# A change to a kernel

A Trainium2 kernel in raw Bass. Each change is traced through the code before it is run; then its result is given, and at the end why.

## The inputs

From the reference program:

~~~python
D_MODEL = 1024
BATCH = 1
SEQ = 256
DEPTH = 2
DEC_BATCH = 8
DEC_SEQ = 8
PAST_LEN = 256
PAGE_SIZE = 128
N_EVEN = (DEPTH + 1) // 2
N_ODD = DEPTH // 2
MOBA_HEADS = 8
MOBA_HEAD_DIM = 64
MOBA_BLOCK = 256
MOBA_TOPK = 3
QUERY_BLOCK = 128
ROPE_THETA = 10000.0
HG_HEADS = 4
HG_DK = 128
HG_DV = 128
HG_CHUNK = 64
LRU_WIDTH = D_MODEL
LRU_HEADS = 4
LRU_BLOCK = LRU_WIDTH // LRU_HEADS
CONV_WIDTH = 4
LRU_C = 8.0
N_GROUPS = 4
EXPERTS_PER_GROUP = 4
N_EXPERTS = N_GROUPS * EXPERTS_PER_GROUP
EXPERT_TOPK = 2
EXPERT_FF = D_MODEL // 2
NORM_EPS = 1e-6
MOBA_WIDTH = MOBA_HEADS * MOBA_HEAD_DIM
HG_KEY_WIDTH = HG_HEADS * HG_DK
HG_VAL_WIDTH = HG_HEADS * HG_DV
EVEN_SPLITS = (MOBA_WIDTH, 2 * MOBA_WIDTH, 3 * MOBA_WIDTH,
               3 * MOBA_WIDTH + HG_KEY_WIDTH,
               3 * MOBA_WIDTH + 2 * HG_KEY_WIDTH,
               3 * MOBA_WIDTH + 2 * HG_KEY_WIDTH + HG_VAL_WIDTH)
EVEN_IN_WIDTH = 3 * MOBA_WIDTH + 2 * HG_KEY_WIDTH + 2 * HG_VAL_WIDTH
~~~

The reference program's inputs, by name, type and shape:

~~~text
x_prompt: float32 [1, 256, 1024]
x_sample: float32 [8, 8, 1024]
c_prompt: float32 [1, 1024]
c_sample: float32 [8, 1024]
cache_k: float32 [1, 20, 128, 8, 64]
cache_v: float32 [1, 20, 128, 8, 64]
state_hgrn: float32 [1, 8, 4, 128, 128]
state_conv: float32 [1, 8, 3, 1024]
state_lru: float32 [1, 8, 1024]
page_table: int32 [8, 2]
ada_w: float32 [2, 1024, 6144]
ada_b: float32 [2, 6144]
norm_mix: float32 [2, 1024]
norm_ffn: float32 [2, 1024]
norm_final: float32 [1024]
w_in_even: float32 [1, 1024, 3584]
w_out_even: float32 [1, 1024, 1024]
hg_lower_bounds: float32 [2, 512]
hg_norm_w: float32 [1, 128]
w_in_odd: float32 [1, 1024, 2048]
conv_w: float32 [1, 4, 1024]
conv_b: float32 [1, 1024]
lru_wa: float32 [1, 4, 256, 256]
lru_ba: float32 [1, 1024]
lru_wx: float32 [1, 4, 256, 256]
lru_bx: float32 [1, 1024]
lru_lambda: float32 [1, 1024]
w_out_odd: float32 [1, 1024, 1024]
router_group_w: float32 [2, 1024, 4]
router_group_b: float32 [2, 4]
router_expert_w: float32 [2, 1024, 16]
router_expert_b: float32 [2, 16]
moe_w1: float32 [2, 16, 1024, 512]
moe_w3: float32 [2, 16, 1024, 512]
moe_w2: float32 [2, 16, 512, 1024]
~~~

## The kernel

This version passes the check below. Parts that the changes do not touch are left out, as marked.

~~~python
from contextlib import ExitStack
import numpy as np
import concourse.bass as bass
from concourse import mybir
P = 128
D = 1024
DT = D // P
NP_TOK, NS_SEQ, S_LEN = 256, 8, 8
NS_TOK = NS_SEQ * S_LEN
T = NP_TOK + NS_TOK
NSEQ = 1 + NS_SEQ
TT = 3
TROWS = (128, 128, 64)
HEADS, DH = 8, 64
PAIRS = HEADS // 2
HG = 4
CH = 8
NCHUNK = T // CH
PAGE = 128
PAST_PAGES = 2
GROUPS, EPG = 4, 4
NE = GROUPS * EPG
FF = 512
FT = FF // P
CONV = 4
N_PHYS = 20
EPS = 1e-6
SCALE = DH ** -0.5
FAR = -1e30
WIN = 72
SLOTS = 128
NOWHERE = 1000.0
PIECE = 4096
RING = 4
ADA_PIECES = 12
ADA_LAGS = 2
ADA_BESIDE = (1, 1, 1, 1, 1, 1, 0, 0, 0, 0)
ADA_HEADS = ADA_PIECES - ADA_LAGS - sum(ADA_BESIDE)
AT_ADA = 0
AT_EVEN = ADA_PIECES
AT_ADA1 = AT_EVEN + 4
AT_QKV = AT_ADA1 + ADA_PIECES - ADA_HEADS
AT_ADA_LATE = AT_QKV + 3
AT_EVEN_OUT = AT_ADA_LATE + ADA_HEADS
AT_MOE = (AT_EVEN_OUT + 2, AT_EVEN_OUT + 2 + 3 * NE + 7)
AT_ODD = AT_MOE[0] + 3 * NE
AT_LRU = AT_ODD + 4
AT_ODD_OUT = AT_LRU + 1
N_PIECES = AT_MOE[1] + 3 * NE
W1, W3, W2 = (0, 2, 5, 8), (1, 4, 7, 10), (3, 6, 9, 11)
assert AT_ODD_OUT + 2 == AT_MOE[1] and N_PIECES % RING == 0 and ADA_PIECES % RING == 0
C_ADAB = 0
C_NMIX = C_ADAB + 96
C_NFFN = C_NMIX + 16
C_NFIN = C_NFFN + 16
C_LB = C_NFIN + 8
C_HGW = C_LB + 8
C_CONVW = C_HGW + 1
C_CONVB = C_CONVW + 32
C_BA = C_CONVB + 8
C_BX = C_BA + 8
C_LAM = C_BX + 8
N_COLS = C_LAM + 8
K_ID = 0
K_COS = K_ID + P
K_SIN = K_COS + TT * DH
K_MP = K_SIN + TT * DH
K_MS = K_MP + 384
K_CM = K_MS + 256
K_RANK = K_CM + 4
K_EPS = K_RANK + 4
K_TRI = K_EPS + 1
K_IOTA = K_TRI + P
K_SGN = K_IOTA + P
K_OFF = K_SGN + NE
N_CONST = K_OFF + NE
ALU = mybir.AluOpType
ACT = mybir.ActivationFunctionType
F32 = mybir.dt.float32
BF16 = mybir.dt.bfloat16
AX = mybir.AxisListType.X
class Chain:
    def __init__(self, eng, sem):
        self.eng, self.sem, self.n, self.it, self.per = eng, sem, 0, None, 0
    def enter(self, it, per):
        self.it, self.per, self.start = it, per, self.n
    def leave(self, trips):
        assert self.n - self.start == self.per, (self.n - self.start, self.per)
        self.n, self.it = self.start + self.per * trips, None
    def __call__(self, ins):
        ins.then_inc(self.sem, 1)
        self.n += 1
        self.eng.wait_ge(self.sem, self.n if self.it is None else self.it * self.per + self.n)
def build(nc, I, O):
    ctx = ExitStack()
    with ctx:
        sems = {}
        def sem(name):
            if name not in sems:
                sems[name] = ctx.enter_context(nc.semaphore(name))
            return sems[name]
        def sb(name, *shape, dt=F32):
            return ctx.enter_context(nc.sbuf_tensor(name, list(shape), dt))
# ... lines 104 to 121 left out
        SCR = 24064
        scr = sb("scr", P, SCR)
        banks = ctx.enter_context(nc.psum_tensor("banks", [P, 8, 512], F32))
        ps = [banks[:, b, :] for b in range(8)]
        sadd = sb("sadd", P, 2, NS_TOK)
        def carve(at, *shape):
            n = int(np.prod(shape))
            assert at + n <= SCR, (at, n)
            v = scr[:, at:at + n]
            if len(shape) == 1:
                return v
            names = "abcd"[:len(shape)]
            return v.rearrange(f"p ({' '.join(names)}) -> p {' '.join(names)}",
                               **{c: s for c, s in zip(names, shape)})
        ident = const[:, K_ID:K_ID + P]
        B = HG * T
# ... lines 138 to 147 left out
        S_END = carve(12 * B, NSEQ, HG, P)
        S_ST = carve(12 * B + NSEQ * 512, 8, HG, P)
# ... lines 150 to 156 left out
        QX = carve(7168, PAIRS, NS_SEQ, 64)
        KV = [carve(at, 2, 2, 512) for at in (9216, 11264, 12 * B, 12 * B + 2048)]
# ... lines 159 to 161 left out
        assert 14912 <= 12 * B
        rt1 = carve(12 * B + NSEQ * 512, 512)
        rt2 = carve(12 * B + NSEQ * 512 + 512, 512)
        mixT = tmp
        mrow0 = carve(0, 1024)[0:NSEQ].rearrange("p (b n) -> p b n", b=2)
        mrow1 = tmp[0:NSEQ, 0:4, :].rearrange("p m t -> p (m t)")[:, 0:1024].rearrange("p (b n) -> p b n", b=2)
        mrow2 = carve(12 * B + NSEQ * 512 + 1024, 1024)[0:NSEQ].rearrange("p (b n) -> p b n", b=2)
        def mrow(j):
            return (mrow0 if j < ADA_PIECES else mrow1 if j < 2 * ADA_PIECES - ADA_HEADS else mrow2)[:, j % 2, :]
        def ada_bank(j):
            return (j % 2, 2) if j < ADA_PIECES else (4, 5) if j < 2 * ADA_PIECES - ADA_HEADS else (6, 7)
        gT = carve(0, DT, T)
        recP = carve(2560, DT, NP_TOK + 3)
        recS = carve(4632, DT, NS_SEQ, S_LEN + 3)
        hist = carve(21120, DT, NS_SEQ, 3)
        xc = carve(5336, DT, T)
        rT = carve(7896, DT, T)
        iT = carve(10456, DT, T)
        aT = carve(13016, DT, T)
        t1 = carve(15576, DT, T)
        hs = carve(18136, DT, T)
        lsp = carve(20696, 6, DT)
        lru0 = carve(20760, DT, NS_SEQ)
        ends = carve(20824, DT, NSEQ)
        cst = carve(20900, DT, NSEQ, 3)
        lg = carve(0, TT, 20)
        rt = carve(64, TT, 96)
        comb = carve(352, TT, NE + 4)
        slot = carve(412, TT, NE + 4)
        sel = carve(472, TT, NE)
        fits = carve(520, 16)
        yacc = carve(4840, DT, T)
        cdiag = carve(600, TT, P)
        cb = carve(1000, 2, T)
        sig = carve(1640, 2, T)
        act = carve(2280, 2, FT, T)
        pick = carve(600, TT * 4 * WIN // 2).bitcast(BF16)\
            .rearrange("p (t e n) -> p t e n", t=TT, e=4)
        spread = carve(1464, 2, TT, SLOTS)
        now = carve(2232, 2, TT, 4)
        back = carve(2256, T)
        sg = carve(2576, 2, FT, WIN)
        utok = carve(7400, TT, D)
        uparts = carve(15848, 3 * TT * D // 2).bitcast(BF16).rearrange("p (i t n) -> p i t n", i=3, t=TT)
        acts = carve(10472, 4, FT, SLOTS)
        xe = carve(12520, DT, 4, WIN)
        ye = carve(14824, 2, 512)
        def shift(s):
            l, w = s // 2, s % 2
            return mods[:, l, 24 * w:24 * w + 8, :]
        def gate(s):
            l, w = s // 2, s % 2
            return mods[:, l, 24 * w + 16:24 * w + 24, :]
        block = ctx.enter_context(nc.Block())
        @block.sync
        def _(sp):
            for s in range(RING):
                sp.dma_start(ring[s][:, :], I["w"][s, :, :]).then_inc(sem(f"piece_in{s}"), 16)
            with sp.Fori(1, N_PIECES // RING) as r:
                for s in range(RING):
                    sp.wait_ge(sem(f"piece_used{s}"), r)
                    sp.dma_start(ring[s][:, :], I["w"][r * RING + s, :, :]).then_inc(sem(f"piece_in{s}"), 16)
        @block.gpsimd
        def _(pool):
            pool.dma_start(pages[:, :], I["pages"]).then_inc(sem("pages_in"), 16)
            pool.memset(ones[:, :], 1.0).then_inc(sem("ones_ready"), 1)
            pool.wait_ge(sem("hgrn_done"), 1)
            pool.dma_start(O["hgrn"], S_END).then_inc(sem("hgrn_stored"), 16)
            pool.wait_ge(sem("pages_in"), 16)
            for b in range(NS_SEQ):
                if b == 2:
                    pool.wait_ge(sem("hgrn_stored"), 16)
                if b >= 4:
                    pool.wait_ge(sem("spv_used"), b - 3)
                for g in range(PAST_PAGES):
                    pg = pool.value_load(pages[0:1, 2 * b + g:2 * b + g + 1], min_val=0, max_val=N_PHYS - 1)
                    for i, src in enumerate((I["kT"], I["v"])):
                        pool.dma_start(KV[b % 4][:, i, g, :], src[bass.ds(pg, 1), :, :].rearrange("o p n -> p (o n)"))\
                            .then_inc(sem(f"past_in{b % 4}"), 16)
                if b == 3:
                    for n, (name, src) in enumerate((("k", ktk), ("v", vtok))):
                        pool.wait_ge(sem("qkv_ev"), 6 + 3 * n)
                        pool.dma_start(O[name][0:256, :].rearrange("(t p) n -> p t n", p=P), src[:, 0:2, :])\
                            .then_inc(sem("kv_stored"), 16)
                        pool.dma_start(O[name][256:T, :], src[0:64, 2, :]).then_inc(sem("kv_stored"), 16)
            def zero(l):
                pool.wait_ge(sem("u_ready"), 2 * l + 2)
                pool.memset(yacc, 0.0).then_inc(sem("zeroed"), 1)
                pool.memset(acts, 0.0).then_inc(sem("zeroed"), 1)
            psteps = Chain(pool, sem("pool_step"))
            def split(l):
                for t, r in enumerate(TROWS):
                    u = utok[0:r, t, :]
                    pool.wait_ge(sem("utok_ev"), 6 * l + 2 * t + 2)
                    psteps(pool.tensor_tensor(u, u, uparts[0:r, 0, t, :], ALU.subtract))
                    psteps(pool.tensor_copy(uparts[0:r, 1, t, :], u))
                    psteps(pool.tensor_tensor(u, u, uparts[0:r, 1, t, :], ALU.subtract))
                    pool.tensor_copy(uparts[0:r, 2, t, :], u).then_inc(sem("utok_split"), 1)
            pool.wait_ge(sem("kv_stored"), 64)
            zero(0)
            split(0)
            pool.wait_ge(sem("h_ready"), 2)
            pool.dma_start(hist, I["convT"]).then_inc(sem("hist_in"), 16)
            pool.dma_start(lru0, I["lruT"]).then_inc(sem("hist_in"), 16)
            pool.wait_ge(sem("ends_ready"), 1)
            pool.dma_start(O["lruT"], ends).then_inc(sem("ends_stored"), 16)
            pool.dma_start(O["convT"], cst).then_inc(sem("ends_stored"), 16)
            zero(1)
            split(1)
            pool.wait_ge(sem("hgrn_stored"), 16)
            pool.wait_ge(sem("ends_stored"), 32)
        @block.scalar
        def _(e):
            def loads(*which):
                for name, dst in which:
                    e.dma_start(dst, I[name]).then_inc(sem(f"{name}_in"), 16)
            loads(("cT", cT[:, :, :]), ("const", const[:, :]), ("cols", cols[:, :]), ("xT", hT[:, :, :]))
            def norm(n):
                if n == 0:
                    e.wait_ge(sem("xT_in"), 16)
                    e.wait_ge(sem("const_in"), 16)
                else:
                    e.wait_ge(sem("h_ready"), n)
                for c in range(2):
                    e.activation(tmp[:, 4 * c:4 * c + 4, :], hT[:, 4 * c:4 * c + 4, :], ACT.Square)\
                        .then_inc(sem("sq_ready"), 1)
                e.wait_ge(sem("sumsq_ready"), n + 1)
                e.activation(stat[:, 0:2], ps[7][:, 0:2], ACT.Sqrt, bias=const[:, K_EPS:K_EPS + 1], scale=1.0 / D)\
                    .then_inc(sem("rms_ready"), 1)
                e.activation(stat[0:64, 2:3], ps[7][0:64, 2:3], ACT.Sqrt, bias=const[0:64, K_EPS:K_EPS + 1],
                             scale=1.0 / D).then_inc(sem("rms_ready"), 1)
            def router(l):
                for n, (dst, src) in enumerate(((rt[:, :, 4:8], rt[:, :, 0:4]), (rt[:, :, 41:42], rt[:, :, 40:41]))):
                    e.wait_ge(sem("rexp_in"), 2 * l + n + 1)
                    e.activation(dst, src, ACT.Exp).then_inc(sem("rexp_out"), 1)
            def dense(l):
                def expert(n, it=None):
                    for f in range(FT):
                        k = n * FT + f
                        base = 0 if it is None else it * (4 * FT)
                        e.wait_ge(sem(f"h1_ps{l}"), base + k + 1)
                        if it is not None or k >= 2:
                            e.wait_ge(sem(f"h13_used{l}"), base + k - 1)
                        e.activation(sig[:, f % 2, :], ps[2 * (f % 2)][:, 0:T], ACT.Sigmoid)\
                            .then_inc(sem(f"sg_ready{l}"), 1)
# ... lines 307 to 311 left out
            def routed(l):
                def four(it=None):
                    def k(x, per):
                        return x if it is None else it * per + x
                    for d in range(DT):
                        e.wait_ge(sem(f"xe_ps{l}"), k(d + 1, DT))
                        e.copy(xe[:, d, :, :], ps[5 + d % 2][:, 0:4 * WIN].rearrange("p (e n) -> p e n", e=4))\
                            .then_inc(sem(f"xe_ev{l}"), 1)
                    for n in range(4):
                        e.wait_ge(sem(f"h1_ps{l}"), k(n + 1, 4))
                        if it is not None or n >= 2:
                            e.wait_ge(sem(f"act_in{l}"), k(n - 1, 4))
                        e.activation(sg[:, n % 2, :, :], ps[2 + n % 2][:, 0:FT * WIN].rearrange("p (f n) -> p f n", f=FT),
                                     ACT.Sigmoid).then_inc(sem(f"sg_ready{l}"), 1)
                        if n >= 2:
                            e.wait_ge(sem(f"ye_ps{l}"), k(n - 1, 2))
                            e.copy(ye[:, 1, :], ps[6][:, :]).then_inc(sem(f"ye_eva{l}"), 1)
# ... lines 329 to 331 left out
            def experts(l):
                for n in range(6):
                    t, d0 = n // 2, 512 * (n % 2)
                    e.wait_ge(sem("utok_ps"), 6 * l + n + 1)
                    e.copy(uparts[0:TROWS[t], 0, t, d0:d0 + 512], ps[n % 4][0:TROWS[t], :])
                    e.copy(utok[0:TROWS[t], t, d0:d0 + 512], ps[n % 4][0:TROWS[t], :]).then_inc(sem("utok_ev"), 1)
                router(l)
                e.wait_ge(sem("over_ready"), l + 1)
                over = e.value_load(over_i[0:1, 0:1], min_val=0, max_val=T)
                with e.If(over > 0):
                    dense(l)
                with e.Else():
                    routed(l)
            def ada_row(j, trips=None):
                k = 0 if trips is None else trips * RING
                e.wait_ge(sem("ada_ps"), k + j + 1)
                if trips is not None or j >= 2:
                    e.wait_ge(sem("ada_turned"), k + j - 1)
                e.copy(mrow(j), ps[ada_bank(j)[0]][0:NSEQ, :]).then_inc(sem("ada_row"), 1)
# ... lines 351 to 372 left out
            for h in range(HEADS):
                if 1 <= h <= ADA_HEADS:
                    ada_row(2 * ADA_PIECES - ADA_HEADS + h - 1)
                e.wait_ge(sem("pmax_ready"), h + 1)
                for q, (lo, hi) in enumerate(((0, 128), (128, 384))):
                    e.activation(sc[:, h % 2, lo:hi], sc[:, h % 2, lo:hi], ACT.Exp, bias=sm[:, h % 2, q:q + 1],
                                 accum_out=sm[:, h % 2, 4 + q:5 + q]).then_inc(sem("pexp_ready"), 1)
# ... lines 380 to 408 left out
        def _(pe):
            mm = pe.matmul
            def piece(n, rounds=None):
                v = 16 * (n // RING + 1)
                pe.wait_ge(sem(f"piece_in{n % RING}"), v if rounds is None else rounds * 16 + v)
            gone = []
            def used(n):
                gone.append(n % RING)
            def group(out, pairs, first=True, final=True):
                for i, (a, b) in enumerate(pairs):
                    last = mm(out, a, b, start=(first and i == 0), stop=(final and i == len(pairs) - 1))
                    if gone and i < len(pairs) - 1:
                        last.then_inc(sem(f"piece_used{gone.pop(0)}"), 1)
                return last
            def norm(n):
                for c in range(2):
                    pe.wait_ge(sem("sq_ready"), 2 * n + c + 1)
                for t, rows in enumerate(TROWS):
                    last = group(ps[7][0:rows, t:t + 1],
                                 [(tmp[:, k, P * t:P * t + rows], ones[:, 0:1]) for k in range(DT)])
                last.then_inc(sem("sumsq_ready"), 1)
                pe.wait_ge(sem("rdiag_ready"), n + 1)
                for t, rows in enumerate(TROWS):
                    last = mm(ps[6][:, P * t:P * t + rows], ones[0:rows, :], diag[0:rows, t, 0:rows],
                              start=True, stop=True)
                last.then_inc(sem("rstd_ready"), 1)
            def project(at, src, name, n0=0, src_tiles=DT):
                piece(at)
                for m in range(4):
                    n = n0 + m
                    if n >= 4:
                        pe.wait_ge(sem(f"{name}_ev"), n - 3)
                    last = group(ps[n % 4][:, 0:T],
                                 [(w8[at % RING][:, k, P * m:P * m + P], src[:, k, :]) for k in range(DT)])
                    last.then_inc(sem(f"{name}_ps"), 1)
                used(at)
            pe.wait_ge(sem("cT_in"), 16)
            def ada_product(j, at, trips=None):
                k = 0 if trips is None else trips * RING
                bank = ps[ada_bank(j)[0]]
                piece(at, trips)
                if j >= ADA_PIECES:
                    pe.wait_ge(sem("ada_row"), j)
                elif trips is not None or j >= 2:
                    pe.wait_ge(sem("ada_row"), k + j - 1)
                group(bank[0:NSEQ, :], [(cT[:, kk, :], w8[at % RING][:, kk, :]) for kk in range(DT)])\
                    .then_inc(sem("ada_ps"), 1)
                used(at)
            def ada_turn(j, trips=None):
                k = 0 if trips is None else trips * RING
                pe.wait_ge(sem("ada_row"), k + j + 1)
                if trips is not None or j >= 1:
                    pe.wait_ge(sem("ada_ev"), k + j)
                bank = ps[ada_bank(j)[1]]
                for m in range(4):
                    last = mm(bank[:, NSEQ * m:NSEQ * m + NSEQ], mrow(j)[:, P * m:P * m + P],
                              ident[0:NSEQ, 0:NSEQ], start=True, stop=True)
                last.then_inc(sem("ada_turned"), 1)
# ... lines 467 to 484 left out
            for d in range(CH):
                if d == 1:
                    pe.wait_ge(sem("ada_row"), ADA_PIECES + 1)
                X = (xlag, xlag2)[d % 2]
# ... lines 489 to 496 left out
            def turn(t, which=(0, 1)):
                rows = TROWS[t]
                if t == 0:
                    pe.wait_ge(sem("ktil_ready"), 1)
                for n in which:
                    src = (suf, prj[:, 8:12, :])[n]
                    if 2 * t + n >= 1:
                        pe.wait_ge(sem("turn_ev"), 2 * t + n)
                    for h in range(HG):
                        last = pe.transpose(ps[7][0:rows, P * h:P * h + P], src[:, h, P * t:P * t + rows], ident)
                    last.then_inc(sem("turn_ps"), 1)
# ... lines 508 to 522 left out
            def outputs(G):
                if G < 8:
                    pe.wait_ge(sem("chain"), 2 * G + 2)
                if G >= 1:
                    pe.wait_ge(sem("inter_ev"), G)
                for c in range(4):
                    j = 4 * G + c
                    for h in range(HG):
                        S = S_ST[:, j % 8, h, :] if G < 8 else S_END[:, j - 31, h, :]
                        last = mm(ps[6][:, 32 * h + 8 * c:32 * h + 8 * c + 8], S, prj[:, h, 8 * j:8 * j + 8],
                                  start=True, stop=True)
                last.then_inc(sem("inter_ps"), 1)
# ... lines 535 to 559 left out
            pe.wait_ge(sem("osq_ready"), 1)
            for t, rows in enumerate(TROWS):
                for h in range(HG):
                    last = mm(ps[7][0:rows, 4 * t + h:4 * t + h + 1], tlag[:, h, P * t:P * t + rows], ones[:, 0:1],
# ... lines 564 to 566 left out
            for h in range(HG):
                for t, rows in enumerate(TROWS):
                    last = mm(ps[h][:, P * t:P * t + rows], ones[0:rows, :], odiag[0:rows, t, h, 0:rows],
                              start=True, stop=True)
# ... lines 571 to 573 left out
            for i in range(3):
                piece(AT_QKV + i)
                for t, rows in enumerate(TROWS):
                    if n >= 6:
                        pe.wait_ge(sem("qkv_ev"), n - 5)
# ... lines 579 to 583 left out
            for src in (qtok, ktk):
                for t, rows in enumerate(TROWS):
                    pe.wait_ge(sem("qkv_ev"), max(n - 5, 6))
                    for p in range(PAIRS):
# ... lines 588 to 593 left out
            def prompt_scores(h):
                p, e = h // 2, 64 * (h % 2)
                if h >= 2:
                    pe.wait_ge(sem("pmask_done"), h - 1)
                o = ps[h % 2]
                mm(o[:, 0:128], qT[e:e + 64, p, 0:128], kTn[e:e + 64, p, 0:128], start=True, stop=True)
                mm(o[:, 128:384], qT[e:e + 64, p, 128:256], kTn[e:e + 64, p, 0:256], start=True, stop=True)\
                    .then_inc(sem("pscore_ps"), 1)
# ... lines 602 to 664 left out
            def project_out(at, src, name):
                for i in range(2):
                    project(at + i, src, name, 4 * i)
            pe.wait_ge(sem("spv_ev"), 4)
            project_out(AT_EVEN_OUT, mixT, "res0")
            def router(l):
                pe.wait_ge(sem("u_ready"), 2 * l + 2)
                if l == 0:
                    pe.wait_ge(sem("rw_in"), 16)
                    pe.wait_ge(sem("rb_in"), 16)
                for t, rows in enumerate(TROWS):
                    last = group(ps[5][0:rows, 20 * t:20 * t + 20],
                                 [(uT[:, k, P * t:P * t + rows], rw[:, l, k, :]) for k in range(DT)]
                                 + [(ones[0:1, 0:rows], rb[0:1, l, :])])
                last.then_inc(sem("logits_ps"), 1)
            def dense(l):
                def expert(n, it=None):
                    at1, at3, at2 = (AT_MOE[l] + w[n] for w in (W1, W3, W2))
                    r3 = None if it is None else it * 3
                    def k(v, per):
                        return v if it is None else it * (4 * per) + v
                    pe.wait_ge(sem(f"cdiag_ready{l}"), k(n + 1, 1))
                    for t, rows in enumerate(TROWS):
                        last = mm(ps[7][:, P * t:P * t + rows], ones[0:rows, :], cdiag[0:rows, t, 0:rows],
                                  start=True, stop=True)
# ... lines 690 to 692 left out
                    for f in range(FT):
                        g = FT * n + f
                        if it is not None or g >= 2:
                            pe.wait_ge(sem(f"h13_used{l}"), k(g - 1, FT))
                        for i, at in enumerate((at1, at3)):
                            w = w8[at % RING]
                            last = group(ps[2 * (f % 2) + i][:, 0:T],
# ... lines 700 to 705 left out
                    for m in range(DT):
                        g = DT * n + m
                        if it is not None or g >= 3:
                            pe.wait_ge(sem(f"out_ev{l}"), k(g - 2, DT))
                        last = group(ps[4 + m % 3][:, 0:T],
                                     [(w4[at2 % RING][:, f, P * m:P * m + P], act[:, n % 2, f, :]) for f in range(FT)])
                        last.then_inc(sem(f"out_ps{l}"), 1)
                    used(at2)
                for n in range(4):
                    expert(n)
                with pe.Fori(1, 4) as it:
                    for n in range(4):
                        expert(n, it)
                group(ps[7][:, 0:1], [(ones[:, :], ones[:, 0:1])] * 2)
            def slots(l):
                for n in range(6):
                    t, d0 = n // 2, 4 * (n % 2)
                    rows = TROWS[t]
                    if n >= 4:
                        pe.wait_ge(sem("utok_ev"), 6 * l + n - 3)
                    for d in range(4):
                        last = pe.transpose(ps[n % 4][0:rows, P * d:P * d + P], uT[:, d0 + d, P * t:P * t + rows], ident)
                    last.then_inc(sem("utok_ps"), 1)
                pe.wait_ge(sem("sel_ready"), l + 1)
                tri = const[:, K_TRI:K_TRI + P]
                for t, rows in enumerate(TROWS):
                    group(ps[6][0:rows, NE * t:NE * t + NE],
                          [(ones[:, 0:rows], sel[:, i, :]) for i in range(t)] + [(tri[0:rows, 0:rows], sel[0:rows, t, :])])
                group(ps[6][:, 64:64 + NE], [(ones[0:r, :], sel[0:r, t, :]) for t, r in enumerate(TROWS)])\
                    .then_inc(sem("pos_ps"), 1)
            def routed(l):
                def four(it=None):
                    def k(x, per):
                        return x if it is None else it * per + x
                    later = it is not None
                    r3 = it * 3 if later else None
                    at1, at3, at2 = ([AT_MOE[l] + x for x in w] for w in (W1, W3, W2))
                    pe.wait_ge(sem(f"pick_ready{l}"), k(1, 1))
                    if not later:
                        pe.wait_ge(sem("utok_split"), TT * (l + 1))
                    for d in range(DT):
                        if later or d >= 2:
                            pe.wait_ge(sem(f"xe_ev{l}"), k(d - 1, DT))
                        last = group(ps[5 + d % 2][:, 0:4 * WIN].rearrange("p (e n) -> p e n", e=4),
                                     [(uparts[0:r, i, t, P * d:P * d + P], pick[0:r, t, :, :])
                                      for t, r in enumerate(TROWS) for i in range(3)])
                        last.then_inc(sem(f"xe_ps{l}"), 1)
                    pe.wait_ge(sem(f"xe_ev{l}"), k(DT, DT))
                    def hidden(e, at, bank, name):
                        piece(at, r3)
                        if name == "h1" and (later or e >= 2):
                            pe.wait_ge(sem(f"act_in{l}"), k(e - 1, 4))
                        if name == "h3" and (later or e >= 1):
                            pe.wait_ge(sem(f"act_in{l}"), k(e, 4))
                        for f in range(FT):
                            last = group(ps[bank][:, WIN * f:WIN * f + WIN],
                                         [(w8[at % RING][:, kk, P * f:P * f + P], xe[:, kk, e, :]) for kk in range(DT)])
                        last.then_inc(sem(f"{name}_ps{l}"), 1)
                        used(at)
                    def outputs_of(e):
                        at, pair = at2[e], e // 2
                        piece(at, r3)
                        if e % 2 == 0 and (later or pair >= 1):
                            pe.wait_ge(sem(f"ye_evv{l}"), k(pair, 2))
                            pe.wait_ge(sem(f"ye_eva{l}"), k(pair, 2))
                        pe.wait_ge(sem(f"act_in{l}"), k(e + 1, 4))
                        for half in range(2):
                            last = group(ps[5 + half], [(acts[:, e, f, :], w4[at % RING][:, f, 512 * half:512 * half + 512])
                                                        for f in range(FT)], first=(e % 2 == 0), final=(e % 2 == 1))
                        if e % 2:
                            last.then_inc(sem(f"ye_ps{l}"), 1)
                        used(at)
                    def scatter(pair):
                        pe.wait_ge(sem(f"spread_ready{l}"), k(pair + 1, 2))
                        if later or pair >= 1:
                            pe.wait_ge(sem(f"out_ev{l}"), k(8 * pair - 2, 16))
                        for t, r in enumerate(TROWS):
                            last = group(ps[1][:, P * t:P * t + r], [(spread[0:r, i, t, :], ident[0:r, 0:r]) for i in range(2)])
                        last.then_inc(sem(f"back_ps{l}"), 1)
                        pe.wait_ge(sem(f"ye_evv{l}"), k(pair + 1, 2))
                        pe.wait_ge(sem(f"ye_eva{l}"), k(pair + 1, 2))
                        pe.wait_ge(sem(f"back_ev{l}"), k(pair + 1, 2))
                        for d in range(DT):
                            if d >= 3:
                                pe.wait_ge(sem(f"out_ev{l}"), k(8 * pair + d - 2, 16))
                            elif d < 2 and (later or pair >= 1):
                                pe.wait_ge(sem(f"out_ev{l}"), k(8 * pair + d - 1, 16))
                            mm(ps[(7, 0, 1)[d % 3]][:, 0:T], ye[:, d // 4, P * (d % 4):P * (d % 4) + P], back,
# ... lines 794 to 811 left out
            def experts(l):
                slots(l)
                pe.wait_ge(sem("over_ready"), l + 1)
                over = pe.value_load(over_i[0:1, 0:1], min_val=0, max_val=T)
                before = list(gone)
                with pe.If(over > 0):
                    dense(l)
                after = list(gone)
                gone[:] = before
                with pe.Else():
                    routed(l)
                assert gone == after
            norm(1)
            router(0)
# ... lines 826 to 845 left out
            norm(4)
            assert not gone
        @block.vector
        def _(v):
            step = Chain(v, sem("v_step"))
            tt, ts, stt, cp = v.tensor_tensor, v.tensor_scalar, v.scalar_tensor_tensor, v.tensor_copy
            MUL, ADD, SUB, MAX, MIN, EQ, GE = ALU.mult, ALU.add, ALU.subtract, ALU.max, ALU.min, ALU.is_equal, ALU.is_ge
            def over(ap, n, axis=2):
                s = list(ap.shape)
                return ap.unsqueeze(axis).broadcast_to(s[:axis] + [n] + s[axis:])
            def bt(x):
                return x.rearrange("p (b t) -> p b t", t=S_LEN)
            def bt3(x):
                return x.rearrange("p m (b t) -> p m b t", t=S_LEN)
            def norm_roots(n):
                v.wait_ge(sem("rms_ready"), 2 * n + 2)
                step(v.reciprocal(stat[:, 4:6], stat[:, 0:2]))
                step(v.reciprocal(stat[0:64, 6:7], stat[0:64, 2:3]))
                for t, rows in enumerate(TROWS):
                    last = ts(diag[0:rows, t, :], ident[0:rows, :], stat[0:rows, 4 + t:5 + t], None, MUL)
                last.then_inc(sem("rdiag_ready"), 1)
                v.wait_ge(sem("rstd_ready"), n + 1)
                step(tt(tmp[:, :, :], hT[:, :, :], over(ps[6][:, 0:T], DT, 1), MUL))
            def norm(n):
                if n:
# ... lines 871 to 876 left out
                for m in range(DT):
                    ts(uT[:, m, 0:NP_TOK], tmp[:, m, 0:NP_TOK], gain[:, n, m, 0:1], shift(n)[:, m, 0:1], MUL, ADD)
                step(tt(bt3(uT[:, :, NP_TOK:T]), bt3(tmp[:, :, NP_TOK:T]), over(gain[:, n, :, 1:NSEQ], S_LEN, 3), MUL))
                tt(bt3(uT[:, :, NP_TOK:T]), bt3(uT[:, :, NP_TOK:T]), over(shift(n)[:, :, 1:NSEQ], S_LEN, 3), ADD)\
                    .then_inc(sem("u_ready"), 1)
            def residual(n, name):
                for m in range(DT):
                    v.wait_ge(sem(f"{name}_ps"), m + 1)
                    src = ps[m % 4]
                    step(tt(bt(sadd[:, m % 2, :]), bt(src[:, NP_TOK:T]), over(gate(n)[:, m, 1:NSEQ], S_LEN), MUL))
                    stt(hT[:, m, 0:NP_TOK], src[:, 0:NP_TOK], gate(n)[:, m, 0:1], hT[:, m, 0:NP_TOK], MUL, ADD)\
                        .then_inc(sem(f"{name}_ev"), 1)
                    last = tt(hT[:, m, NP_TOK:T], hT[:, m, NP_TOK:T], sadd[:, m % 2, :], ADD)
                last.then_inc(sem("h_ready"), 1)
            def top1(src, m, eq, c, oh):
                step(v.tensor_reduce(rt[:, :, m:m + 1], src, AX, MAX))
                step(tt(rt[:, :, eq:eq + 4], src, rt[:, :, m:m + 1].broadcast_to([P, TT, 4]), GE))
                step(tt(rt[:, :, eq:eq + 4], rt[:, :, eq:eq + 4], over(const[:, K_RANK:K_RANK + 4], TT, 1), MUL))
                step(v.tensor_reduce(rt[:, :, c:c + 1], rt[:, :, eq:eq + 4], AX, MAX))
                step(tt(rt[:, :, oh:oh + 4], rt[:, :, eq:eq + 4], rt[:, :, c:c + 1].broadcast_to([P, TT, 4]), EQ))
            def router(l):
                if l == 0:
# ... lines 899 to 904 left out
                top1(lg[:, :, 0:4], 8, 12, 16, 20)
                tt(rt[:, :, 0:4], lg[:, :, 0:4], rt[:, :, 8:9].broadcast_to([P, TT, 4]), SUB).then_inc(sem("rexp_in"), 1)
                for g in range(GROUPS):
                    last = tt(rt[:, :, 24 + 4 * g:28 + 4 * g], lg[:, :, 4 + 4 * g:8 + 4 * g],
                              rt[:, :, 20 + g:21 + g].broadcast_to([P, TT, 4]), MUL)
                step(last)
                step(tt(rt[:, :, 24:32], rt[:, :, 24:32], rt[:, :, 32:40], ADD))
# ... lines 912 to 921 left out
                step(tt(rt[:, :, 69:70], rt[:, :, 68:69], rt[:, :, 41:42], MUL))
                tt(rt[:, :, 52:56], rt[:, :, 52:56], rt[:, :, 68:69].broadcast_to([P, TT, 4]), MUL)
                step(tt(rt[:, :, 64:68], rt[:, :, 64:68], rt[:, :, 69:70].broadcast_to([P, TT, 4]), MUL))
                step(tt(rt[:, :, 72:76], rt[:, :, 52:56], rt[:, :, 64:68], ADD))
                for g in range(GROUPS):
                    last = tt(comb[:, :, 4 * g:4 * g + 4], rt[:, :, 72:76],
                              rt[:, :, 20 + g:21 + g].broadcast_to([P, TT, 4]), MUL)
                step(last)
            def slots(l):
                sgn, off = const[:, K_SGN:K_SGN + NE], const[:, K_OFF:K_OFF + NE]
                slots_ = slot[:, :, 0:NE]
                step(ts(sel, comb[:, :, 0:NE], 0.0, None, ALU.is_gt))
                v.memset(slot, 0.0).then_inc(sem("sel_ready"), 1)
                v.wait_ge(sem("sel_ready"), l + 1)
                v.wait_ge(sem("pos_ps"), l + 1)
                cp(slot[:, 0:2, 0:NE], ps[6][:, 0:2 * NE].rearrange("p (t n) -> p t n", t=2))
                step(cp(slot[0:64, 2, 0:NE], ps[6][0:64, 2 * NE:3 * NE]))
                v.tensor_reduce(fits[0:1, 0:1], ps[6][0:1, 64:64 + NE], AX, MAX)
                v.tensor_reduce(fits[0:1, 4:12], ps[6][0:1, 64:64 + NE].rearrange("p (a b) -> p a b", b=2), AX, ADD)
                step(tt(slots_, slots_, over(sgn, TT, 1), MUL))
                step(v.tensor_reduce(fits[0:1, 1:2], fits[0:1, 4:12], AX, MAX))
                ts(fits[0:1, 0:1], fits[0:1, 0:1], -float(WIN), None, ADD)
                ts(fits[0:1, 1:2], fits[0:1, 1:2], -float(SLOTS), None, ADD)
                step(tt(slots_, slots_, over(off, TT, 1), ADD))
                step(ts(fits[0:1, 2:3], fits[0:1, 0:1], fits[0:1, 1:2], None, MAX))
                step(tt(slots_, slots_, sel, MUL))
                ts(over_i[0:1, 0:1], fits[0:1, 2:3], 0.0, None, MAX).then_inc(sem("over_ready"), 1)
                step(ts(slots_, slots_, -NOWHERE, None, ADD))
            def routed(l):
                link = Chain(v, sem(f"expert_step{l}"))
                iota = const[:, K_IOTA:K_IOTA + SLOTS]
                def picks(after=None):
                    at = slice(0, 4) if after is None else bass.ds(after * 4 + 4, 4)
                    cp(now[:, 0, :, :], slot[:, :, at])
                    link(cp(now[:, 1, :, :], comb[:, :, at]))
                    for e in range(4):
                        w = iota[:, 0:WIN] if e % 2 == 0 else iota[:, SLOTS - WIN:SLOTS]
                        last = tt(pick[:, :, e, :], over(w, TT, 1), now[:, 0, :, e:e + 1].broadcast_to([P, TT, WIN]), EQ)
                    last.then_inc(sem(f"pick_ready{l}"), 1)
                def four(it=None):
                    def k(x, per):
                        return x if it is None else it * per + x
                    later = it is not None
                    def spread_pair(pair):
                        if later or pair >= 1:
                            v.wait_ge(sem(f"back_ps{l}"), k(pair, 2))
                        for i in range(2):
                            for t, r in enumerate(TROWS):
                                e = 2 * pair + i
                                last = ts(spread[0:r, i, t, :], iota[0:r, :], now[0:r, 0, t, e:e + 1],
                                          now[0:r, 1, t, e:e + 1], EQ, MUL)
                        last.then_inc(sem(f"spread_ready{l}"), 1)
                    def gated(e):
                        lo = 0 if e % 2 == 0 else SLOTS - WIN
                        a, s = acts[:, e, :, lo:lo + WIN], sg[:, e % 2, :, :]
                        h1, h3 = (ps[b][:, 0:FT * WIN].rearrange("p (f n) -> p f n", f=FT) for b in (2 + e % 2, 4))
                        v.wait_ge(sem(f"sg_ready{l}"), k(e + 1, 4))
                        link(tt(s, s, h1, MUL))
                        v.wait_ge(sem(f"h3_ps{l}"), k(e + 1, 4))
                        tt(a, s, h3, MUL).then_inc(sem(f"act_in{l}"), 1)
                    def half_out(pair):
                        v.wait_ge(sem(f"ye_ps{l}"), k(pair + 1, 2))
                        cp(ye[:, 0, :], ps[5][:, :]).then_inc(sem(f"ye_evv{l}"), 1)
                    def gather_out(pair):
                        v.wait_ge(sem(f"back_ps{l}"), k(pair + 1, 2))
                        cp(back, ps[1][:, 0:T]).then_inc(sem(f"back_ev{l}"), 1)
                    def add_out(pair):
                        for d in range(DT):
                            v.wait_ge(sem(f"out_ps{l}"), k(8 * pair + d + 1, 16))
                            tt(yacc[:, d, :], yacc[:, d, :], ps[(7, 0, 1)[d % 3]][:, 0:T], ADD).then_inc(sem(f"out_ev{l}"), 1)
                    spread_pair(0)
                    gated(0)
                    gated(1)
                    half_out(0)
                    gated(2)
                    gather_out(0)
                    add_out(0)
                    spread_pair(1)
                    gated(3)
                    picks(0 if it is None else it)
                    half_out(1)
                    gather_out(1)
                    add_out(1)
                    v.wait_ge(sem(f"out_ev{l}"), k(16, 16))
# ... lines 1006 to 1011 left out
            def experts(l):
# ... lines 1013 to 1021 left out
                for m in range(DT):
                    stt(hT[:, m, 0:NP_TOK], yacc[:, m, 0:NP_TOK], gate(n)[:, m, 0:1], hT[:, m, 0:NP_TOK], MUL, ADD)
                step(tt(bt3(yacc[:, :, NP_TOK:T]), bt3(yacc[:, :, NP_TOK:T]), over(gate(n)[:, :, 1:NSEQ], S_LEN, 3), MUL))
                tt(hT[:, :, NP_TOK:T], hT[:, :, NP_TOK:T], yacc[:, :, NP_TOK:T], ADD).then_inc(sem("h_ready"), 1)
            def dense(l):
                step = Chain(v, sem(f"expert_step{l}"))
                def expert(n, it=None):
                    def k(x, per):
                        return x if it is None else it * (4 * per) + x
                    if it is not None or n >= 1:
                        v.wait_ge(sem(f"cb_ps{l}"), k(n, 1))
                    for t, rows in enumerate(TROWS):
                        c = comb[0:rows, t, n:n + 1] if it is None else comb[0:rows, t, bass.ds(it * 4 + n, 1)]
                        last = ts(cdiag[0:rows, t, :], ident[0:rows, :], c, None, MUL)
                    last.then_inc(sem(f"cdiag_ready{l}"), 1)
# ... lines 1037 to 1061 left out
            def ada(j, trips=None):
                at = 4 * j if trips is None else trips * (4 * RING) + 4 * j
                v.wait_ge(sem("ada_turned"), j + 1 if trips is None else trips * RING + (j + 1))
                tt(flat_mods[:, bass.ds(at, 4), :],
                   ps[ada_bank(j)[1]][:, 0:4 * NSEQ].rearrange("p (m b) -> p m b", b=NSEQ),
                   over(cols[:, bass.ds(at + C_ADAB, 4)], NSEQ), ADD).then_inc(sem("ada_ev"), 1)
            def gains(l):
                v.wait_ge(sem("ada_ev"), ADA_PIECES * (l + 1))
                for w in range(2):
                    c = (C_NMIX, C_NFFN)[w] + 8 * l
                    last = stt(gain[:, 2 * l + w, :, :], mods[:, l, 24 * w + 8:24 * w + 16, :], 1.0,
                               over(cols[:, c:c + 8], NSEQ), ADD, MUL)
                step(last)
            for j in range(RING):
# ... lines 1076 to 1096 left out
            def c8(x):
                return x.rearrange("p h (c t) -> p (h c) t", t=CH)
            def lag_out(d):
                v.wait_ge(sem("lag_ps"), d + 1)
                s = banks[:, 4 * (d % 2):4 * (d % 2) + 4, 0:NCHUNK * (CH - d)].rearrange("p h (c t) -> p h c t", t=CH - d)
                vals = v_.rearrange("p h (c t) -> p h c t", t=CH)[:, :, :, 0:CH - d]
                dst = (oB if d == 0 else tlag).rearrange("p h (c t) -> p h c t", t=CH)[:, :, :, d:CH]
                last = tt(dst, s, vals, MUL)
                last.then_inc(sem("lag_ev"), 1)
                v.wait_ge(sem("lag_ev"), d + 1)
                if d:
                    step(tt(c8(oB)[:, :, d:CH], c8(oB)[:, :, d:CH], c8(tlag)[:, :, d:CH], ADD))
# ... lines 1109 to 1134 left out
            def turn(t):
                rows = TROWS[t]
                v.wait_ge(sem("turn_ps"), 2 * t + 1)
                cp(ktok[0:rows, t % 2, :], ps[7][0:rows, :]).then_inc(sem("turn_ev"), 1)
                v.wait_ge(sem("turn_ps"), 2 * t + 2)
                for c in range(4):
                    last = ts(vexp[0:rows, t % 2, c, :], ps[7][0:rows, :], const[0:rows, K_CM + c:K_CM + c + 1], None, MUL)
                last.then_inc(sem("turn_ev"), 1)
            def chain(G):
                for half in range(2):
                    u = 2 * G + half
                    v.wait_ge(sem("upd_ps"), u + 1)
                    for c in (2 * half, 2 * half + 1):
# ... lines 1148 to 1155 left out
                        for h in range(HG):
                            S = S_ST[:, j % 8, h, :] if G < 8 else S_END[:, j - 31, h, :]
                            So = (S_END[:, 0, h, :] if j == 31 else S_ST[:, (j + 1) % 8, h, :]) if G < 8 else S
                            U = ps[2 * (u % 2) + h // 2][:, 256 * (h % 2) + P * (c % 2):256 * (h % 2) + P * (c % 2) + P]
# ... lines 1160 to 1164 left out
            def inter(G):
                v.wait_ge(sem("inter_ps"), G + 1)
                tt(oB[:, :, 32 * G:32 * G + 32], oB[:, :, 32 * G:32 * G + 32],
                   ps[6][:, 0:128].rearrange("p (h n) -> p h n", h=HG), ADD).then_inc(sem("inter_ev"), 1)
# ... lines 1169 to 1185 left out
            step(v.reciprocal(stat[0:64, 40:44], stat[0:64, 24:28]))
            for t, rows in enumerate(TROWS):
                for h in range(HG):
                    c = 32 + 4 * t + h
# ... lines 1190 to 1196 left out
            for n in range(9):
                t, rows = n % 3, TROWS[n % 3]
                v.wait_ge(sem("qkv_ps"), n + 1)
                src = ps[n % 6][0:rows, :]
# ... lines 1201 to 1207 left out
                sin = const[0:rows, K_SIN + DH * t:K_SIN + DH * t + DH]
                tt(a, x, over(cos, HEADS, 1), MUL)
                tt(b[:, :, 0:32], x[:, :, 32:64], over(sin[:, 0:32], HEADS, 1), MUL)
                step(tt(b[:, :, 32:64], x[:, :, 0:32], over(sin[:, 32:64], HEADS, 1), MUL))
                dst = (qtok, ktk)[n // 3][0:rows, t, :]
                tt(dst, rt1[0:rows, :], rt2[0:rows, :], ADD).then_inc(sem("qkv_ev"), 1)
                v.wait_ge(sem("qkv_ev"), n + 1)
            for n in range(9, 15):
                w, t = (n - 9) // 3, n % 3
                rows = TROWS[t]
                v.wait_ge(sem("qkv_ps"), n + 1)
                cp(qkT[:, w, :, P * t:P * t + rows], ps[n % 6][:, :].rearrange("p (a n) -> p a n", a=4)[:, :, 0:rows])\
# ... lines 1220 to 1226 left out
            def prompt_front(h):
                s = sm[:, h % 2, :]
                v.wait_ge(sem("pscore_ps"), h + 1)
                x = sc[:, h % 2, :]
                stt(x, ps[h % 2][:, 0:384], SCALE, const[:, K_MP:K_MP + 384], MUL, ADD).then_inc(sem("pmask_done"), 1)
                v.wait_ge(sem("pmask_done"), h + 1)
                v.tensor_reduce(s[:, 2:3], x[:, 0:128], AX, MAX)
                step(v.tensor_reduce(s[:, 3:4], x[:, 128:384], AX, MAX))
                ts(s[:, 0:2], s[:, 2:4], -1.0, None, MUL).then_inc(sem("pmax_ready"), 1)
# ... lines 1236 to 1287 left out
            L = [lsp[:, i, :] for i in range(6)]
# ... lines 1289 to 1337 left out
            v.wait_ge(sem("lru_ev"), 16)
            tt(rT, rT, over(L[5], T), MUL).then_inc(sem("loga_ready"), 1)
            step(tt(iT, iT, xc, MUL))
            v.wait_ge(sem("a_ready"), 2)
# ... lines 1342 to 1361 left out
_OUTS = {"yT": (P, DT, T), "k": (T, 512), "v": (T, 512), "hgrn": (P, NSEQ, HG, P),
         "convT": (P, DT, NSEQ, 3), "lruT": (P, DT, NSEQ)}
def shape_constants():
    f = np.float32
    K = np.zeros((P, N_CONST), f)
# ... lines 1367 to 1369 left out
    pos = np.concatenate([np.arange(NP_TOK), np.tile(PAST_PAGES * PAGE + np.arange(S_LEN), NS_SEQ)]).astype(f)
# ... lines 1371 to 1394 left out
def kernel(**a):
# ... lines 1396 to 1398 left out
    def feat(x):
        return np.ascontiguousarray(x.reshape(x.shape[0], -1, P).transpose(2, 1, 0))
    def columns(x):
        return x.reshape(-1, P).T
    def pieces(w, n):
        k = w.shape[0] // P
        return w.reshape(k, P, -1, n).transpose(2, 1, 0, 3).reshape(-1, P, k * n)
# ... lines 1406 to 1433 left out
    I = {k[3:]: nc.dram_tensor(k, x.shape, mybir.dt.from_np(x.dtype), kind="ExternalInput").ap() for k, x in arrays.items()}
    O = {k: nc.dram_tensor(f"out_{k}", s, F32, kind="ExternalOutput").ap() for k, s in _OUTS.items()}
# ... lines 1436 to 1442 left out
    C = np.ascontiguousarray
# ... lines 1444 to 1448 left out
~~~

## The check

Each version is built for the chip and then run in the instruction-level simulator with its race detector on. The run must end, and the outputs must be finite and agree with the reference within bounds. A version can fail by a data race, a semaphore race, a deadlock, NaN or inf, wrong values, a read of memory that it has not written, or a refusal by the build. The simulator fills memory that was never written with NaN and refuses most reads of bytes that still belong to an earlier tile.

## Change 1, to the kernel above

~~~diff
--- before.py
+++ after.py
@@ -195,8 +195,10 @@
         cb = carve(1000, 2, T)
         sig = carve(1640, 2, T)
         act = carve(2280, 2, FT, T)
-        pick = carve(600, TT * 4 * WIN // 2).bitcast(BF16)\
+        pick0 = carve(600, TT, 4, WIN)
+        pick = carve(22400, TT * 4 * WIN // 2).bitcast(BF16)\
             .rearrange("p (t e n) -> p t e n", t=TT, e=4)
+        rest = carve(21312, D)
         spread = carve(1464, 2, TT, SLOTS)
         now = carve(2232, 2, TT, 4)
         back = carve(2256, T)
@@ -251,9 +253,9 @@
             psteps = Chain(pool, sem("pool_step"))
             def split(l):
                 for t, r in enumerate(TROWS):
-                    u = utok[0:r, t, :]
+                    u = rest[0:r, :]
                     pool.wait_ge(sem("utok_ev"), 6 * l + 2 * t + 2)
-                    psteps(pool.tensor_tensor(u, u, uparts[0:r, 0, t, :], ALU.subtract))
+                    psteps(pool.tensor_tensor(u, utok[0:r, t, :], uparts[0:r, 0, t, :], ALU.subtract))
                     psteps(pool.tensor_copy(uparts[0:r, 1, t, :], u))
                     psteps(pool.tensor_tensor(u, u, uparts[0:r, 1, t, :], ALU.subtract))
                     pool.tensor_copy(uparts[0:r, 2, t, :], u).then_inc(sem("utok_split"), 1)
@@ -741,14 +743,17 @@
                     r3 = it * 3 if later else None
                     at1, at3, at2 = ([AT_MOE[l] + x for x in w] for w in (W1, W3, W2))
                     pe.wait_ge(sem(f"pick_ready{l}"), k(1, 1))
-                    if not later:
+                    if later:
                         pe.wait_ge(sem("utok_split"), TT * (l + 1))
+                    else:
+                        pe.wait_ge(sem("utok_ev"), 6 * l + 6)
                     for d in range(DT):
                         if later or d >= 2:
                             pe.wait_ge(sem(f"xe_ev{l}"), k(d - 1, DT))
                         last = group(ps[5 + d % 2][:, 0:4 * WIN].rearrange("p (e n) -> p e n", e=4),
                                      [(uparts[0:r, i, t, P * d:P * d + P], pick[0:r, t, :, :])
-                                      for t, r in enumerate(TROWS) for i in range(3)])
+                                      for t, r in enumerate(TROWS) for i in range(3)] if later else
+                                     [(utok[0:r, t, P * d:P * d + P], pick0[0:r, t, :, :]) for t, r in enumerate(TROWS)])
                         last.then_inc(sem(f"xe_ps{l}"), 1)
                     pe.wait_ge(sem(f"xe_ev{l}"), k(DT, DT))
                     def hidden(e, at, bank, name):
@@ -956,7 +961,7 @@
                     link(cp(now[:, 1, :, :], comb[:, :, at]))
                     for e in range(4):
                         w = iota[:, 0:WIN] if e % 2 == 0 else iota[:, SLOTS - WIN:SLOTS]
-                        last = tt(pick[:, :, e, :], over(w, TT, 1), now[:, 0, :, e:e + 1].broadcast_to([P, TT, WIN]), EQ)
+                        last = tt((pick0 if after is None else pick)[:, :, e, :], over(w, TT, 1), now[:, 0, :, e:e + 1].broadcast_to([P, TT, WIN]), EQ)
                     last.then_inc(sem(f"pick_ready{l}"), 1)
                 def four(it=None):
                     def k(x, per):
~~~

### Trace

1. The hunks in order.
 - Carves: `pick0 = carve(600, TT, 4, WIN)` is new and fp32. `pick` (bf16) moves from word 600 to word 22400. `rest = carve(21312, D)` is new, one row of 1024 words per partition.
 - Pool `split`: `u` changes from `utok[0:r, t, :]` to `rest[0:r, :]`, and the first subtract reads `utok` and writes `rest`. Semaphores are `utok_ev`, `pool_step`, `utok_split`.
 - PE `four`: the first trip waits on `utok_ev` 6l+6 in place of `utok_split`; later trips wait on `utok_split` 3(l+1). The first trip multiplies `utok` by `pick0` into banks 5 and 6.
 - Vector `picks`: the destination is `pick0` when `after is None`, else `pick`.

2. Do the new carves overlap live data? `pick0` takes 3*4*72 = 864 words, 600 to 1464, and `spread` starts at 1464. `fits` ends at 536. `cdiag` and `cb` share the range only in the dense branch, which is exclusive with the routed one. `rest` covers 21312 to 22336, and `hist` is 21120 + 192, ending at 21312. `pick` covers 22400 to 22832, below SCR 24064. `uparts` is 15848 + 4608, ending at 20456. `cst` ends at 21116. Among the printed routed and odd-layer carves there is no overlap.

3. Are earlier users of 21312..22832 finished? `S_ST` is 19968 to 24064, and `mrow2` is 20992 to 22016. `mrow2` is written by ACT in `ada_row` during heads 1 to 4 and read by PE in `ada_turn`. PE later issues the transposes with `utok_ps`, ACT waits on that before incrementing `utok_ev`, and Pool waits `utok_ev` >= 2 before its first write of `rest`. PE matmuls complete in program order by the Trainium skill's page "TensorE: Matmul & The Clock Gate". `S_ST` is older still: its PE readers precede those transposes, and its Vector writers precede them through `u_ready`. Some carves of the attention phase are left out (lines 138 to 147, 150 to 156, 159 to 161) and are not guessed at.

4. Does PE read `utok` and `pick0` after their writes? ACT copies six halves of `utok`, incrementing `utok_ev` each time. For l=0 PE waits 6, for l=1 it waits 12, which are exactly the totals. `pick0` is filled by Vector for e = 0..3 on all 128 partitions, with `pick_ready` on the last write; PE waits `k(1, 1)` = 1. The slices are [0:r] of both, r = 128, 128, 64. Both operands are now fp32, as in the transposes with `ident`. Output is 4*72 = 288 columns, within one bank. Closed by `pe.wait_ge(sem("utok_ev"), 6 * l + 6)`.

5. Can Pool now disturb `utok` under PE's first trip? The new subtract only reads `utok`; its writes go to `rest` and to `uparts[1]`, `uparts[2]`. PE's first trip does not read `uparts`. These two readers of `utok` do not conflict. This is where `rest` is needed, and the intended overlap is sound between engines.

6. Later trips: `uparts` parts 1 and 2 come from Pool. `utok_split` reaches 3 after l=0 and 6 after l=1; PE waits 3 and 6 before the first `later` product. `uparts` part 0 is written by ACT before `utok_ev`, already waited for. `pick` is written in `picks(0)` on Vector and signalled by `pick_ready`, `k(1, 1)` = it+1: at it=1 the value 2, at it=3 the value 4. The rewrite of `pick` for it=2 follows Vector's waits for `h3_ps` of the current trip, which PE raises after its `xe` products. That closes too.

7. Pool `split` by hand, l=0.
 - t=0, r=128: wait `utok_ev` 2. Subtract writes `rest`, `psteps` waits. Copy `rest` to `uparts[1,0]`, `psteps` waits. Subtract in place, `psteps` waits. Then `pool.tensor_copy(uparts[0:r, 2, t, :], u).then_inc(sem("utok_split"), 1)` reads `rest`, with no wait after it.
 - t=1, r=128: `pool.wait_ge(sem("utok_ev"), 4)`, then the subtract writes `rest[0:128, :]`.
 Is that write ordered after the t=0 copy's read? In the old code `u` was `utok[:, 0]` then `utok[:, 1]`, different words, so no order was needed. Now both are 21312..22336.

8. Search for a wait that covers it. `utok_ev` is incremented by ACT after copying from PSUM; ACT does not wait on `utok_split` or `pool_step` between t=0 and t=1, so value 4 may be present long before. `pool_step` counts the three earlier instructions only; its next wait stands after the overwriting subtract. `utok_split` is waited for by PE only, never by Pool. The same gap recurs from t=1 to t=2, and in layer 1. From split(0) to split(1) many waits intervene, with `zero(1)` behind them, and only the within-loop gaps matter.

9. Does the engine order it by itself? The Trainium skill's GPSIMD page says completion does not hold back the next Pool instruction, and that a core starts N+1 when it finishes its share of N. Both instructions start at partition 0, so each core reads and rewrites only its own 16 partitions. Stale bytes from another core are therefore not the issue, and values would probably be right. The page promises no completion order for a read followed by an overwrite within a core, though.

10. How does the kernel treat such pairs elsewhere? In the rope loop, `tt(dst, rt1..., rt2..., ADD).then_inc(sem("qkv_ev"), 1)` is followed by `v.wait_ge(sem("qkv_ev"), n + 1)` before `rt1` is rewritten by the same engine; the next printed accesses that need it are exactly such overwrites. `residual` alternates `sadd[:, m % 2, :]` so that a `step` wait lies between read and overwrite. This discipline fits a race detector that counts same-engine read-then-write pairs as unordered without a semaphore. The split pair lacks it.

11. Legality: Pool touches only SBUF in `split`, subtract and copy are fp32 or bf16 elementwise, and all operands start at partition 0. The bf16 `pick` at word 22400 is 4-byte aligned. The `[128, 3, 72]` Vector comparison writes into fp32 `pick0` without trouble. Nothing here suggests a refusal.

12. Weighing: addresses, counts and cross-engine waits close. The fault that remains is the single `rest` buffer reused across t with no wait between the final copy's read and the next subtract's write. It is present on every run in both layers, since `split` is executed whichever branch is taken. Values would likely be right, so the expected first report is a race on `rest` on Pool at t=1; the doubt left is whether the detector accepts program order on one Pool queue for this pair.

Verdict before the run: it fails with a data race (chance of passing: 16 in 100).

### Result

The version failed with a data race.

~~~text
RaceCondition: Single-core race (core 0)
WRITE(scr) without proper synchronization with prior op READ(scr) which is Pool instruction #50, but this WRITE is only synchronized with Pool instructions through #49.
Prior Instruction I-364 :  PL TensorCopy wait:S[pool_step]>=3 out=[dt.bfloat16@scr_set+37840:[[48128, 128], [1, 1024]]] in=[dt.float32@scr_set+21312:[[24064, 128], [1, 1024]]]  update:S[utok_split]++1
Current Instruction I-366 :  PL TensorTensor wait:S[utok_ev]>=4 out=[dt.float32@scr_set+21312:[[24064, 128], [1, 1024]]] in=[dt.float32@scr_set+8424:[[24064, 128], [1, 1024]], dt.bfloat16@scr_set+32720:[[48128, 128], [1, 1024]]] op=AluOpType.subtract  update:S[pool_step]++1
~~~

## Why change 1 failed

Another version passed the same check. Against the failing version:

~~~diff
--- before.py
+++ after.py
@@ -254,6 +254,8 @@
             def split(l):
                 for t, r in enumerate(TROWS):
                     u = rest[0:r, :]
+                    if TT * l + t:
+                        pool.wait_ge(sem("utok_split"), TT * l + t)
                     pool.wait_ge(sem("utok_ev"), 6 * l + 2 * t + 2)
                     psteps(pool.tensor_tensor(u, utok[0:r, t, :], uparts[0:r, 0, t, :], ALU.subtract))
                     psteps(pool.tensor_copy(uparts[0:r, 1, t, :], u))
~~~

`u = rest[0:r, :]` puts every row tile of `split` in the same words from 21312. At t=0 the last instruction, `pool.tensor_copy(uparts[0:r, 2, t, :], u).then_inc(sem("utok_split"), 1)`, reads `rest`; no Pool wait follows on its semaphore. At t=1 Pool waits only for `utok_ev` 4, which ACT raises without regard to that copy, and subtracts into `rest`. The operands match: I-364 writes bf16 element 2·15848 + 6144 = 37840 (part 2, t=0); I-366 reads `utok` at 7400 + 1024 = 8424 and writes 21312. `pool_step` 3 covers Pool through #49, not #50. Formerly `u` was a different `utok` tile for each t.

The added `pool.wait_ge(sem("utok_split"), TT * l + t)` waits for 1 before t=1, 2 before t=2 and 3 before layer 1, so each earlier copy has completed. The message supplies the rule: program order on Pool does not count as synchronisation.

On a chip this pair is likely harmless (not run). Both operands start at partition 0, so each Q7 core rewrites only the partitions it read, and the GPSIMD page has a core start N+1 after finishing its share of N. The same holds for t=2 with 64 rows. For this pair the repair satisfies the checker rather than curing a chip fault.

The trace in hindsight. The forecast was right, and for the real cause. Steps 7 and 8 decided it: the unwaited copy at t=0, the wait for `utok_ev` 4, and `pool_step` covering only three instructions. The word ranges and semaphore values hold, but step 2 is false in "Among the printed routed and odd-layer carves there is no overlap": the odd-layer carve `gT = carve(0, DT, T)` covers words 0 to 2560 and so all of `pick0`. The old `pick` at word 600 shared words with `gT` too, and the reported race does not involve them.

Step 9 is false in "The page promises no completion order for a read followed by an overwrite within a core": the GPSIMD page says a core starts N+1 as soon as it finishes its share of N, and its warning is about partitions written by a different core.

Step 8's "many waits intervene" is not traced: no printed Pool wait names `utok_split`. In the routed branch PE's wait for it supplies the order; `dense` is partly left out. The result settles step 12's doubt about queue order for this pair. Step 10 inferred the checker's rule from habit.

To carry over. When a Pool loop's scratch changes from one tile per trip to one shared buffer, check that the completion of the last read of each trip is covered by a Pool wait or an explicit drain before the next trip's first write.
